# A change to a kernel

A Trainium2 kernel in raw Bass. Each change is traced through the code before it is run; then its result is given, and at the end why.

## The inputs

From the reference program:

~~~python
D_MODEL = 1024
BATCH = 1
SEQ = 256
DEPTH = 2
GLA_HEADS = 4
GLA_DK = 64
GLA_DV = 128
GLA_KEY = GLA_HEADS * GLA_DK
GLA_VAL = GLA_HEADS * GLA_DV
GATE_RANK = 16
GATE_NORMALIZER = 16.0
CHUNK = 64
CONV_CH = 512
CONV_WIDTH = 31
MIX_WIDTH = GLA_VAL + CONV_CH
IN_COLS = 2 * GLA_KEY + 2 * GLA_VAL + GATE_RANK + 2 * CONV_CH
D_FF = 2816
N_EXPERTS = 8
TOP_K = 2
N_DENSE = (DEPTH + 1) // 2
N_MOE = DEPTH // 2
EPS = 1e-6
kernel_name = "hybrid_gla_conformer_moe_trunk"
_drawn_inputs = setup_inputs
def setup_inputs(seed: int = 0) -> dict:
    key = jax.random.key(seed)
    ks = jax.random.split(key, 24)
    f32 = jnp.float32
    nrm = lambda k, s, sc: jax.random.normal(k, s, f32) * sc
    D = D_MODEL
    return {
        "x": jax.random.normal(ks[0], (BATCH, SEQ, D), f32),
        "ln1_w": 1.0 + nrm(ks[1], (DEPTH, D), 0.02),
        "w_in": nrm(ks[2], (DEPTH, D, IN_COLS), D ** -0.5),
        "w_gate_up": nrm(ks[3], (DEPTH, GATE_RANK, GLA_KEY), GATE_RANK ** -0.5),
        "b_gate": nrm(ks[4], (DEPTH, GLA_KEY), 0.1),
        "gla_norm_w": 1.0 + nrm(ks[5], (DEPTH, GLA_DV), 0.02),
        "conv_w": nrm(ks[6], (DEPTH, CONV_WIDTH, CONV_CH), CONV_WIDTH ** -0.5),
        "conv_b": nrm(ks[7], (DEPTH, CONV_CH), 0.02),
        "cn_w": 1.0 + nrm(ks[8], (DEPTH, CONV_CH), 0.02),
        "cn_b": nrm(ks[9], (DEPTH, CONV_CH), 0.02),
        "w_out": nrm(ks[10], (DEPTH, MIX_WIDTH, D), MIX_WIDTH ** -0.5),
        "ln2_w": 1.0 + nrm(ks[11], (DEPTH, D), 0.02),
        "wd_gate": nrm(ks[12], (N_DENSE, D, D_FF), D ** -0.5),
        "wd_up": nrm(ks[13], (N_DENSE, D, D_FF), D ** -0.5),
        "wd_down": nrm(ks[14], (N_DENSE, D_FF, D), D_FF ** -0.5),
        "w_router": nrm(ks[15], (N_MOE, D, N_EXPERTS), D ** -0.5),
        "we_gate": nrm(ks[16], (N_MOE, N_EXPERTS, D, D_FF), D ** -0.5),
        "we_up": nrm(ks[17], (N_MOE, N_EXPERTS, D, D_FF), D ** -0.5),
        "we_down": nrm(ks[18], (N_MOE, N_EXPERTS, D_FF, D), D_FF ** -0.5),
        "final_norm_w": 1.0 + nrm(ks[19], (D,), 0.02),
    }
def setup_inputs(seed=0):
    import zlib
    import numpy as np
    out = dict(_drawn_inputs(seed))
    spreads = {}
    factors = {}
    for name, (base, spread) in spreads.items():
        noise = np.random.default_rng([zlib.crc32(name.encode()), seed]).standard_normal(out[name].shape)
        drawn = base * np.exp(spread * noise) if base else spread * noise
        out[name] = __import__('jax').numpy.asarray(drawn.astype(out[name].dtype))
    for name, factor in factors.items():
        out[name] = (out[name] * factor).astype(out[name].dtype)
    return out
~~~

## The kernel

This version passes the check below. Parts that the changes do not touch are left out, as marked.

~~~python
from contextlib import ExitStack
import concourse.bass as bass
from concourse import mybir
F32 = mybir.dt.float32
F32R = mybir.dt.float32r
I32 = mybir.dt.int32
U8 = mybir.dt.uint8
ALU = mybir.AluOpType
ACT = mybir.ActivationFunctionType
AX = mybir.AxisListType.X
P = 128
UNIT = 2048
# ... lines 13 to 17 left out
def trunk(nc, x, ln1_w, w_in, w_gate_up, b_gate, gla_norm_w, conv_w, conv_b, cn_w, cn_b, w_out,
          ln2_w, wd_gate, wd_up, wd_down, w_router, we_gate, we_up, we_down, final_norm_w, out):
    _, T, D = x.shape
    L, _, IN_COLS = w_in.shape
    RANK, KEY = w_gate_up.shape[1:]
    DV = gla_norm_w.shape[1]
    TAPS, CH = conv_w.shape[1:]
# ... lines 25 to 28 left out
    NE = w_router.shape[2]
    TT, KD, CT, KT = T // P, D // P, CH // P, KEY // P
    HALF = D // 2
    assert (T, D, DK, DV, KEY, L) == (256, 1024, 64, P, 256, 2) and FF % 512 == 256 and NE == 8
# ... lines 33 to 42 left out
    CHUNKS = FF // 256
# ... lines 44 to 55 left out
    EC = FF // 512 + 1
    plan = []
    for c in range(EC):
        parts = 2 if c < EC - 1 else 1
        plan += [("gate", c, p) for p in range(parts)] + [("up", c, p) for p in range(parts)]
# ... lines 61 to 65 left out
    LAST_UNITS = [at["gate", EC - 1, 0], at["up", EC - 1, 0]]
    GATE_END = [at["gate", c, 1] for c in range(EC - 1)] + [LAST_UNITS[1]]
    UP_END = [at["up", c, 1 if c < EC - 1 else 0] for c in range(EC)]
# ... lines 69 to 79 left out
    with ctx:
        def sem(name):
            return ctx.enter_context(nc.semaphore(name))
        def on(stack):
            return lambda name, shape, dt=F32: stack.enter_context(nc.sbuf_tensor(name, shape, dt))
        sb = on(ctx)
        s_raw = ExitStack()
        raw = [on(s_raw)(f"raw{i}", [P, UNIT]) for i in range(RAW)]
        s_raw.close()
        w_lo = [sb(f"w_lo{i}", [P, UNIT], F32R) for i in range(RAW)]
        w_hi = sb("w_hi", [P, RING, UNIT], F32R)
        X = sb("X", [P, TT, D])
# ... lines 92 to 99 stand in the diff
        masks = sb("masks", [P, 8, P], U8)
        taps = sb("taps", [P, L, TAPS, 2])
        ident4 = sb("ident4", [P, 32])
        NPV = KT + 3 * CT + 1
        pv = sb("pv", [P, L * NPV])
        s_gr = ExitStack()
        gr_mem = on(s_gr)("gr_mem", [P, L, 2 * KD * RANK])
        s_gr.close()
        gr_both = sb("gr_both", [P, L, KD, 2, RANK], F32R)
        gr_hi, gr_lo = gr_both[:, :, :, 0, :], gr_both[:, :, :, 1, :]
        wgu = sb("wgu", [2 * RANK, L, KEY])
        rt = sb("rt", [P, KD, NE])
        eps = sb("eps", [P, 1])
        ss = sb("ss", [P, TT])
        rstd = sb("rstd", [P, TT])
        slot_of = sb("slot_of", [P, ITEMS + 1, TT])
        gate_of = sb("gate_of", [P, ITEMS + 1, TT])
        dest_of = sb("dest_of", [P, NE, TT])
        dest_at = sb("dest_at", [P, 2], I32)
        meta = sb("meta", [P, 1 + EXTRA + 1], I32)
        number = sb("number", [P, EXTRA, NE])
        idle = sb("idle", [P, 64])
        s0 = ExitStack()
        sc = on(s0)
        sc("beside_h", [P, TT, D])
        tap_rows = sc("tap_rows", [P, P])
        pv_rows = sc("pv_rows", [P, P])
        gr_raw = sc("gr_raw", [P, L, KD, RANK])
        rt_raw = sc("rt_raw", [P, KD, NE])
# ... lines 129 to 132 left out
        h = on(s1)("h", [P, TT, D])
# ... lines 134 to 162 left out
        dg = sd("dg", [P, 512])
        dact = sd("dact", [P, 512])
        dT_hi = sd("dT_hi", [P, 2, 2, T], F32R)
        dT_lo = sd("dT_lo", [P, 2, 2, T], F32R)
        s3.close()
        s4 = ExitStack()
# ... lines 169 to 176 stand in the diff
        eT_hi = se("eT_hi", [P, 4, P], F32R)
        eT_lo = se("eT_lo", [P, 4, P], F32R)
        sel = se("sel", [P, TT, P], F32R)
        selT = se("selT", [P, T], F32R)
        cur = se("cur", [P, TT])
# ... lines 182 to 188 left out
        before = se("before", [P, P])
# ... lines 190 to 194 left out
        WBS = ctx.enter_context(nc.psum_tensor("WBS", [P, 4, 512], F32))
        WB = [WBS[:, i, :] for i in range(4)]
# ... lines 197 to 203 left out
        hi_ready, lo_ready, unit_used = sem("hi_ready"), sem("lo_ready"), sem("unit_used")
# ... lines 205 to 225 left out
            "dif_ready", "decay_ready", "qkE_ready", "level_done", "level_read"))
        coarse_read = sem("coarse_read")
        o_done, o_squared, o_summed, o_rooted, o_inverted, og_ready, o_gated, o_turned, mix_hi, mix_lo = (sem(s) for s in (
            "o_done", "o_squared", "o_summed", "o_rooted", "o_inverted", "og_ready", "o_gated", "o_turned", "mix_hi", "mix_lo"))
# ... lines 230 to 235 stand in the diff
        logits_done, route_step, lead_exp, choice_ready, places_done, meta_ready, lead_ready = (sem(s) for s in (
            "logits_done", "route_step", "lead_exp", "choice_ready", "places_done", "meta_ready", "lead_ready"))
        cur_ready, sel_ready, gathered, xs_hi_ready, xs_lo_ready = (sem(s) for s in (
            "cur_ready", "sel_ready", "gathered", "xs_hi_ready", "xs_lo_ready"))
# ... lines 240 to 247 left out
        h_rows = nc.dram_tensor("h_rows", [T, D], F32, kind="Internal").ap()
        y_rows = nc.dram_tensor("y_rows", [1 + 2 * T, D], F32, kind="Internal").ap()
# ... lines 250 to 259 left out
        def param(l, at0, count, k=0):
            return slice(L * at0 + count * l + k, L * at0 + count * l + k + 1)
        DVE_CONV = [[(w % 2 if ON_PE[l][0] == 1 else c, c, w) for w in range(TAPS) for c in range(ON_PE[l][0])] for l in range(L)]
        PE_CONV = [[(i, c, h_, q) for i, c in enumerate(ON_PE[l]) for h_ in range(2) for q in range(QS)] for l in range(L)]
        GROUPS_BEFORE = [0, len(ON_PE[0]), len(ON_PE[0]) + len(ON_PE[1])]
        STEPS_BEFORE = [[sum(len([1 for a, _, _ in DVE_CONV[k] if a == chain]) for k in range(l)) for l in range(L + 1)] for chain in range(2)]
# ... lines 266 to 276 stand in the diff
            return n % RAW, n // RAW + 1
        def ring(item):
            return RING if item is None or isinstance(item, int) else MOE_RING
        taps_x = gr_mem[:, 0, 0:L * QS * 24].rearrange("p (l q b) -> p l q b", l=L, q=QS)
        def conv_operand(i):
# ... lines 282 to 284 left out
        def conv_bank(l, i):
            return WB[[3, 2, 3][i] if len(ON_PE[l]) == 3 else [3, 2][i]]
# ... lines 287 to 292 left out
        def _(sp):
# ... lines 294 to 299 left out
            def load(n, src, k):
                slot, _ = slot_use(n)
                if n >= RAW:
                    sp.wait_ge(unit_used, used(n - RAW))
                if n == 0:
                    dst = raw[0][:].rearrange("p (k c) -> p k c", k=k)
                    sp.dma_start(dst[:, 0:k // 2], src[:, 0:k // 2]).then_inc(first_half_raw, 16)
                    sp.dma_start(dst[:, k // 2:], src[:, k // 2:]).then_inc(raw_ready[0], 16)
                    return
                sp.dma_start(raw[slot][:].rearrange("p (k c) -> p k c", k=k), src).then_inc(raw_ready[slot], 16)
            def load_mixer(l):
                for j, name in enumerate(ORDER[l]):
# ... lines 312 to 316 left out
                    if l == 0 and j == 1:
                        small()
                        sp.dma_start(pv_rows[L * NPV:L * NPV + KD, :], ln2_w[1].rearrange("(k p) -> k p", p=P)).then_inc(rows_ready, 16)
# ... lines 320 to 335 left out
            def load_expert(e, item):
                for u, (what, c, part) in enumerate(plan):
                    slot, _ = slot_use(MOE0 + u)
                    sp.wait_ge(unit_used, item * N_FF + (MOE0 + u - RAW + 1))
# ... lines 340 to 342 left out
                    else:
                        w = wg_v if what == "gate" else wu_v
                        if u in LAST_UNITS:
                            ks = slice(4 * LAST_UNITS.index(u), 4 * LAST_UNITS.index(u) + 4)
# ... lines 347 to 352 left out
            sp.wait_ge(unit_used, used(MOE0 - RAW))
# ... lines 354 to 480 left out
        def _(act):
            def hi(n, item=None):
                slot, use = slot_use(n)
                if item is None:
                    act.wait_ge(raw_ready[slot], 16 * use)
                    if n >= RING:
                        act.wait_ge(unit_used, used(n - RING))
                else:
# ... lines 489 to 491 left out
                    act.wait_ge(unit_used, item * N_FF + (n - ring(item) + 1))
# ... lines 493 to 497 left out
            def square(j, t, unread=None):
                act.activation(h[:, t, :] if unread is None else unread, X[:, t, :], ACT.Square, accum_out=ss[:, t:t + 1]).then_inc(squared, 1)
                act.wait_ge(squared, TT * j + t + 1)
                act.activation(rstd[:, t:t + 1], ss[:, t:t + 1], ACT.Sqrt, scale=1.0 / D, bias=eps[:]).then_inc(rooted, 1)
# ... lines 502 to 513 left out
            def after_unit(n):
                act.wait_ge(unit_used, used(n))
            def mixer(l):
# ... lines 517 to 557 left out
                def gates():
                    act.wait_ge(level_done, 9 * l + 7)
                    for g in range(2):
                        after_unit(number_of(l, f"G{g}"))
                        act.activation(og[:, 512 * g:512 * (g + 1)], in_bank(f"G{g}"), ACT.Silu).then_inc(og_ready, 1)
                def head_squares():
                    act.wait_ge(o_done, l + 1)
                    for t in range(TT):
                        act.activation(o_sq[:, 512 * t:512 * (t + 1)], WB[t], ACT.Square).then_inc(o_squared, 1)
# ... lines 567 to 602 left out
                if l == 0:
# ... lines 604 to 631 left out
                    preload(ACT.Silu)
# ... lines 633 to 641 left out
                else:
# ... lines 643 to 669 left out
                    preload(ACT.Silu)
# ... lines 671 to 683 left out
                for t in range(TT):
                    tok = slice(P * t, P * (t + 1))
                    act.wait_ge(c_varied, TT * l + t + 1)
                    act.activation(c_rms[:, tok], WB[SQUARE_BANK[t]][:, 0:P], ACT.Sqrt, scale=1.0 / CH, bias=eps[:]).then_inc(c_rooted, 1)
                preload(ACT.Silu)
                for t in range(TT):
                    act.wait_ge(c_scaled, TT * l + t + 1)
                    for c in range(CT):
                        act.activation(by_tile[t][:, c, :], acc[:, c, P * t:P * (t + 1)], ACT.Silu,
                                       scale=pv[:, param(l, PV_CW, CT, c)], bias=pv[:, param(l, PV_CBB, CT, c)]).then_inc(c_silu, 1)
                    act.wait_ge(c_silu, CT * (TT * l + t + 1))
                    act.activation(t_hi[:, HEADS:HEADS + CT, P * t:P * (t + 1)], by_tile[t], ACT.Copy).then_inc(c_hi, 1)
                hi(b + N_MIX + 1)
            act.dma_start(lnw[0:KD, 0:P], ln1_w[0].rearrange("(k p) -> k p", p=P)).then_inc(first_lnw_ready, 16)
# ... lines 698 to 714 left out
            mixer(0)
            d0 = DENSE0
            seam(1)
            hi(d0 + 2)
# ... lines 719 to 726 stand in the diff
                if c == 0:
                    act.wait_ge(d_turned, 1)
                else:
                    act.wait_ge(dact_ready, c + 1)
                act.activation(dT_hi[:, c % 2].rearrange("p f t -> p (f t)"), YB[:, 0, :] if c == 0 else dact[:], ACT.Copy).then_inc(dT_hi_ready, 1)
            gate_at = [d0] + [d0 + 3 * c - 1 for c in range(1, CHUNKS)]
            down_at = [d0 + 3 * c + 4 for c in range(CHUNKS - 1)] + [d0 + N_FF - 1]
            done = 3
            for c in range(CHUNKS):
                while done < gate_at[c] + RING - d0:
                    hi(d0 + done)
                    done += 1
                dense_gate(c, gate_at[c])
# ... lines 740 to 755 left out
            for g in range(2):
                act.wait_ge(gathered, g + 1)
                act.activation(xs_hi[:, 4 * g:4 * g + 4, :], YB[:, 2 + g, :].rearrange("p (k j) -> p k j", k=4), ACT.Copy).then_inc(
                    [xs_half_ready, xs_hi_ready][g], 1)
            def xs_half(g, count):
                act.wait_ge(xg_turned, count)
                act.activation(xs_hi[:, 4 * g:4 * g + 4, :], WB[2 * g].rearrange("p (k j) -> p k j", k=4), ACT.Copy).then_inc(
                    [xs_half_ready, xs_hi_ready][g], 1)
            def y_part():
                act.activation(y_hi, YB[:, 0:2, :].rearrange("p a c -> p (a c)"), ACT.Copy, scale=slot_gate[:]).then_inc(y_hi_ready, 1)
            def expert(i, prev, stored=True):
                preload(ACT.Silu)
                for u in range(N_FF):
                    if u >= 2:
                        hi(MOE0 + u, i)
                    if u == 2 and prev is not None:
                        act.wait_ge(unit_used, i * N_FF + MOE0)
# ... lines 773 to 779 left out
                    if LAST_UP + 3 == u:
                        act.wait_ge(unit_used, i * N_FF + (MOE0 + LAST_UP + 1))
                        for g in range(2):
                            xs_half(g, i + 1)
                    for c in range(EC):
# ... lines 785 to 788 left out
                        if GATE_END[c] + LATER_BY[c] == u:
                            act.wait_ge(unit_used, i * N_FF + (MOE0 + GATE_END[c] + 1))
                            act.wait_ge(eact_ready, i * EC + (c + 1))
                            w = 512 if c < EC - 1 else 256
                            act.activation(eg[:, 0:w], WB[c % 2][:, 0:w], ACT.Silu).then_inc(egate_ready, 1)
# ... lines 794 to 807 left out
            for half in range(2):
                if half:
                    act.wait_ge(unit_used, (last + 1) * N_FF + MOE0)
                else:
                    act.wait_ge(y_half_done, last + 1)
                act.activation(y_hi[:, HALF * half:HALF * (half + 1)], YB[:, half, :], ACT.Copy, scale=slot_gate[:]).then_inc(end_hi, 1)
# ... lines 814 to 821 left out
        def _(dve):
# ... lines 823 to 829 left out
            def lo_half(n, part):
                slot, _ = slot_use(n)
                cols = slice(1024 * part, 1024 * (part + 1))
# ... lines 833 to 836 left out
            def normalize(j, t):
# ... lines 838 to 846 left out
                dve.scalar_tensor_tensor(out=h[:, t, :], in0=X[:, t, :], scalar=rstd[:, t:t + 1], in1=weights,
                                         op0=ALU.mult, op1=ALU.mult).then_inc(normed, 1)
            def turned(j, t):
                for g in range(2):
                    q = 2 * t + g
                    dst = (slice(None), slice(4 * g, 4 * g + 4), slice(P * t, P * (t + 1)))
# ... lines 853 to 855 left out
            def residual(t):
                dve.tensor_tensor(X[:, t, :], X[:, t, :], YB[:, 2 * t:2 * t + 2, :].rearrange("p a c -> p (a c)"),
                                  ALU.add).then_inc(added, 1)
# ... lines 859 to 869 left out
            def after_unit(n):
                dve.wait_ge(unit_used, used(n))
# ... lines 872 to 875 left out
            def conv_weights(l, i):
# ... lines 877 to 885 left out
                dve.tensor_tensor(conv_operand(i).rearrange("p q b v j -> p q (b v) j"),
                                  ident4[:].unsqueeze(1).unsqueeze(1).broadcast_to(shape),
                                  some.unsqueeze(3).broadcast_to(shape), ALU.mult).then_inc(shift_w_ready, 1)
            def mixer(l):
                b = BASE[l]
                def conv_input(g):
                    dve.wait_ge(cgate_ready, 2 * l + g + 1)
                    dve.wait_ge(pads_ready, 3 * (l + 1) + 1)
                    dve.tensor_tensor(acc[:, 2:4, :] if g else cu[:, :, PAD:], cgate, in_bank(f"CA{g}").rearrange("p (c t) -> p c t", c=2),
                                      ALU.mult).then_inc(cu_ready, 1)
                def add_ahead(i):
                    c = ON_PE[l][i]
                    for h_ in range(2):
                        for j in range(2):
# ... lines 900 to 902 left out
                            dve.tensor_tensor(part, part, conv_bank(l, i)[64 * j + 32:64 * j + 64, T * h_:T * (h_ + 1) - APART],
                                              ALU.add).then_inc(conv_added, 1)
                def sum_groups(g):
# ... lines 906 to 908 left out
                    if g == 0:
                        for chain in range(2):
                            dve.wait_ge(conv_step[chain], STEPS_BEFORE[chain][l + 1])
                        if ON_PE[l][0] == 1:
                            dve.tensor_tensor(acc[:, 0, :], acc[:, 0, :], acc_odd[:], ALU.add).then_inc(odd_added, 1)
                            dve.wait_ge(odd_added, FIRST_BEFORE[l] + 1)
                        dve.wait_ge(conv_grouped, GROUPS_BEFORE[l + 1])
                    dve.tensor_tensor(acc_sum[:, g], acc[:, 2 * g, :], acc[:, 2 * g + 1, :], ALU.add).then_inc(acc_summed, 1)
                done = [0]
                def conv(count):
                    for chain, c, w in DVE_CONV[l][done[0]:done[0] + count]:
                        dst = acc_odd[:] if chain != c else acc[:, c, :]
                        before_it = len([1 for a, _, k in DVE_CONV[l] if a == chain and k < w])
                        if w == 0:
                            dve.wait_ge(cu_ready, 2 * l + c // 2 + 1)
                            dve.tensor_scalar(dst, cu[:, c, 0:T], taps[:, l, 0, c:c + 1],
                                              pv[:, param(l, PV_CB, CT, c)], ALU.mult, ALU.add).then_inc(conv_step[chain], 1)
                        elif before_it == 0:
                            dve.tensor_scalar(dst, cu[:, c, w:w + T], taps[:, l, w, c:c + 1], None, ALU.mult).then_inc(conv_step[chain], 1)
                        else:
                            dve.wait_ge(conv_step[chain], STEPS_BEFORE[chain][l] + before_it)
                            dve.scalar_tensor_tensor(out=dst, in0=cu[:, c, w:w + T], scalar=taps[:, l, w, c:c + 1],
                                                     in1=dst, op0=ALU.mult, op1=ALU.add).then_inc(conv_step[chain], 1)
                    done[0] += count
                def differences(n):
# ... lines 934 to 945 left out
                    dst = Dif.rearrange("p k (b s) -> p (k b) s", s=2 * s)
                    ref = blocks[:, :, s - 1:s].broadcast_to([P, nb, s])
                    dve.tensor_tensor(dst[:, :, 0:s], ref, blocks[:, :, 0:s], ALU.subtract)
                    dve.tensor_tensor(dst[:, :, s:], blocks[:, :, s:], ref, ALU.subtract).then_inc(dif_ready, 1)
                def halves(a, step, s):
                    return bass.AP(a.tensor, a.offset, [list(a.ap[0]), [step + s, 2], [2 * s, KT * T // (2 * s)], [1, s]])
                def decayed(n):
# ... lines 953 to 958 left out
                    dve.tensor_tensor(halves(qkE[n % 2], KT * T, s), halves(qk[:], KT * T, s), halves(Difs[:, n % 2], 0, s),
                                      ALU.mult).then_inc(qkE_ready, 1)
                def head_sums(t):
                    dve.wait_ge(o_squared, TT * l + t + 1)
                    dve.tensor_reduce(o_ss[:, HEADS * t:HEADS * (t + 1)], o_sq[:, 512 * t:512 * (t + 1)].rearrange("p (a c) -> p a c", c=DV),
                                      AX, ALU.add).then_inc(o_summed, 1)
# ... lines 965 to 976 left out
                def head_lo(g):
                    dve.wait_ge(mix_hi, 2 * l + g + 1)
                    dve.scalar_tensor_tensor(out=t_lo[:, 2 * g:2 * g + 2, :].rearrange("p h t -> p (h t)"),
                                             in0=WB[g], scalar=pv[:, param(l, PV_GN, 1)],
                                             in1=t_hi[:, 2 * g:2 * g + 2, :].rearrange("p h t -> p (h t)").bitcast(F32),
                                             op0=ALU.mult, op1=ALU.subtract).then_inc(mix_lo, 1)
                def level_read_out(n):
# ... lines 984 to 989 left out
                    dst, mask = att[:].rearrange("p r a i -> p (r a) i"), masks[:, n - 1:n, :].broadcast_to([P, 4 * TT, P])
                    src = YB[:, bank:bank + 2, :].rearrange("p r (a i) -> p (r a) i", i=P)
                    if s:
                        dst, mask = (a.rearrange("p q (b w) -> p q b w", w=2 * s)[:, :, :, s:] for a in (dst, mask))
                        src = src[:, :, 0:P // 2].rearrange("p q (b w) -> p q b w", w=s)
                    dve.copy_predicated(dst, mask, src).then_inc(level_read, 1)
                if l:
                    lo(b + 4)
                if l == 0:
# ... lines 999 to 1003 left out
                    dve.tensor_tensor(rt[:], rt_raw[:], YB[:, 2, ln_at:ln_at + KD].unsqueeze(2).broadcast_to([P, KD, NE]),
                                      ALU.mult).then_inc(router_ready, 1)
# ... lines 1006 to 1010 left out
                if l == 0:
                    dve.tensor_reduce(ident4[:], ident[:].rearrange("p (s j) -> p j s", s=4), AX, ALU.add).then_inc(ident4_ready, 1)
# ... lines 1013 to 1131 left out
                for t in range(TT):
                    tok = slice(P * t, P * (t + 1))
                    dve.wait_ge(c_summed, TT * l + t + 1)
                    dve.scalar_tensor_tensor(out=acc[:, :, tok], in0=WB[SUM_BANK[t]][:, 0:P].unsqueeze(1).broadcast_to([P, CT, P]),
                                             scalar=-1.0 / CH, in1=acc[:, :, tok], op0=ALU.mult, op1=ALU.add).then_inc(c_centred, 1)
                lo_half(b + 12, 1)
                for t in range(TT):
                    tok = slice(P * t, P * (t + 1))
# ... lines 1140 to 1142 left out
                    dve.tensor_tensor(acc[:, :, tok], acc[:, :, tok], c_rms[:, tok].unsqueeze(1).broadcast_to([P, CT, P]),
                                      ALU.mult).then_inc(c_scaled, 1)
                lo_half(b + 13, 0)
                for t in range(TT):
                    tok = slice(P * t, P * (t + 1))
                    dve.wait_ge(c_hi, TT * l + t + 1)
                    dve.tensor_tensor(t_lo[:, HEADS:HEADS + CT, tok], c_sq.rearrange("p (c t) -> p c t", c=CT)[:, :, tok],
                                      t_hi[:, HEADS:HEADS + CT, tok].bitcast(F32), ALU.subtract).then_inc(c_lo, 1)
# ... lines 1151 to 1156 left out
            dve.tensor_copy(lnw[:, P:P + KD], YB[:, 1, 0:KD]).then_inc(first_lnw_columns, 1)
            normalize(0, 0)
            normalize(0, 1)
            for half, made, ready in ((0, first_half_hi, first_half_lo), (1, hi_ready, lo_ready)):
                if half:
                    turned(0, 0)
                part = slice(UNIT // 2 * half, UNIT // 2 * (half + 1))
# ... lines 1164 to 1166 left out
            dve.wait_ge(small_hi, L)
            for l in range(L):
                dve.tensor_tensor(gr_lo[:, l], gr_raw[:, l], gr_hi[:, l].bitcast(F32), ALU.subtract).then_inc(small_lo, 1)
            lo(1)
            mixer(0)
# ... lines 1172 to 1183 stand in the diff
                                  dT_hi[:, c % 2].rearrange("p f t -> p (f t)").bitcast(F32), ALU.subtract).then_inc(dT_lo_ready, 1)
            gate_at = [d0] + [d0 + 3 * c - 1 for c in range(1, CHUNKS)]
            up_at = [d0 + 1] + [d0 + 3 * c for c in range(1, CHUNKS)]
            done = 3
            for c in range(CHUNKS):
                while done < gate_at[c] + RING - d0:
                    lo(d0 + done)
                    done += 1
                if c == CHUNKS - 1:
                    lo(d0 + done)
# ... lines 1194 to 1199 stand in the diff
                lo(d0 + done)
                done += 1
            seam(2, BASE[1] - 1)
            mixer(1)
            def x_turn(q):
# ... lines 1205 to 1211 left out
            for half in range(2):
                if half:
                    lo(MOE0 + 1)
                    after_unit(MOE0 - 1)
# ... lines 1216 to 1218 left out
                dve.tensor_tensor(part, part, YB[:, 2 + half, :], ALU.add).then_inc([half_added, added][half], 1)
# ... lines 1220 to 1238 left out
            def normalize_half(half):
                cs = slice(HALF * half, HALF * (half + 1))
                dve.scalar_tensor_tensor(out=h[:, 1, cs], in0=X[:, 1, cs], scalar=rstd[:, 1:2], in1=lnw[:, cs],
                                         op0=ALU.mult, op1=ALU.mult).then_inc([half_normed, normed][half], 1)
            normalize_half(0)
            dve.wait_ge(logits_done, 1)
            lg = YB[:, 0, 0:TT * KD * NE].rearrange("p (t e) -> p t e", t=TT)[:, :, 0:NE]
# ... lines 1246 to 1248 left out
            for t in range(TT):
                ins = dve.scalar_tensor_tensor(out=first[:, t, :], in0=lg[:, t, :], scalar=sorted_lg[:, t, 1:2], in1=prefer[:, t, :],
                                               op0=ALU.is_gt, op1=ALU.add)
            step(ins)
            for t in range(TT):
                ins = dve.scalar_tensor_tensor(out=score[:, t, :], in0=lg[:, t, :], scalar=sorted_lg[:, t, 1:2], in1=first[:, t, :],
                                               op0=ALU.is_ge, op1=ALU.mult)
# ... lines 1256 to 1261 left out
            dve.tensor_tensor(lead[:, :, 0], lead[:, :, 5], rstd[:], ALU.mult).then_inc(lead_ready, 1)
# ... lines 1263 to 1265 left out
            step(dve.tensor_tensor(place, YB[:, 1, 0:TT * NE].rearrange("p (t e) -> p t e", t=TT), chosen, ALU.mult))
# ... lines 1267 to 1272 left out
            step(dve.tensor_scalar(score, second, float(T), 1.0, ALU.mult, ALU.add))
            step(dve.tensor_tensor(dest_of[:].rearrange("p e t -> p t e"), score, each(mark[:, :, 0:1]), ALU.add))
            dve.wait_ge(lead_exp, 1)
            step(dve.tensor_scalar(lead[:, :, 2], lead[:, :, 1], 1.0, None, ALU.add))
            step(dve.reciprocal(lead[:, :, 3], lead[:, :, 2]))
            step(dve.tensor_tensor(lead[:, :, 4], lead[:, :, 3], lead[:, :, 1], ALU.mult))
            step(dve.tensor_tensor(first, first, each(lead[:, :, 3:4]), ALU.mult))
            step(dve.tensor_tensor(second, second, each(lead[:, :, 4:5]), ALU.mult))
            step(dve.tensor_tensor(comb, first, second, ALU.add))
# ... lines 1282 to 1296 left out
            def turn_rows(i, stored):
# ... lines 1298 to 1310 left out
                else:
                    dve.tensor_tensor(slot_gate[:], got[:, 1:2], got[:, 3:4], ALU.add).then_inc(selT_ready, 1)
            step(dve.tensor_copy(slot_of[:, 0:NE, :].rearrange("p e t -> p t e"), place))
            step(dve.tensor_copy(gate_of[:, 0:NE, :].rearrange("p e t -> p t e"), comb))
            def y_part(count):
                dve.wait_ge(y_hi_ready, count)
                dve.scalar_tensor_tensor(out=y_lo, in0=YB[:, 0:2, :].rearrange("p a c -> p (a c)"), scalar=slot_gate[:],
                                         in1=y_hi.bitcast(F32), op0=ALU.mult, op1=ALU.subtract).then_inc(y_lo_ready, 1)
            def xs_part(count):
                for g, ready in enumerate((xs_half_ready, xs_hi_ready)):
                    half = slice(4 * g, 4 * g + 4)
                    dve.wait_ge(ready, count)
                    dve.tensor_tensor(xs_lo[:, half, :], WB[2 * g].rearrange("p (k j) -> p k j", k=4),
                                      xs_hi[:, half, :].bitcast(F32), ALU.subtract).then_inc([xs_lo_half_ready, xs_lo_ready][g], 1)
            def add_quad(r, count, bank):
# ... lines 1326 to 1328 left out
                dst = X[:, t, HALF * half:HALF * (half + 1)]
                dve.tensor_tensor(dst, dst, bank, ALU.add).then_inc(quad_added, 1)
            for g, ready in enumerate((xs_half_ready, xs_hi_ready)):
                half = slice(4 * g, 4 * g + 4)
                dve.wait_ge(ready, 1)
                dve.tensor_tensor(xs_lo[:, half, :], YB[:, 2 + g, :].rearrange("p (k j) -> p k j", k=4),
                                  xs_hi[:, half, :].bitcast(F32), ALU.subtract).then_inc([xs_lo_half_ready, xs_lo_ready][g], 1)
            dve.wait_ge(selT_done, 1)
            dve.tensor_copy(picked[:], WB[1][:, 0:3]).then_inc(picked_ready, 1)
# ... lines 1338 to 1342 left out
            def sum_rows(piece):
# ... lines 1344 to 1347 left out
                dve.tensor_tensor(X[:, t, cs], X[:, t, cs], h[:, rank, cs], ALU.add).then_inc(y_summed, 1)
# ... lines 1349 to 1353 left out
            def tables(part):
# ... lines 1355 to 1357 left out
                if part == 0:
                    step(dve.tensor_tensor_scan(rank[:, 0, :], ones[:, 0:NE], over[:, 0, :], 0.0, ALU.mult, ALU.add))
                    step(dve.tensor_tensor(pick, rank[:, 0:1, :].broadcast_to(shape3), number[:], ALU.is_equal))
                    step(dve.tensor_tensor(pick, pick, over[:, 0:1, :].broadcast_to(shape3), ALU.mult))
                if part in (1, 2):
                    table, values = (slot_of, place) if part == 1 else (gate_of, comb)
                    for t in range(TT):
                        ins = dve.tensor_tensor(prod[:, t], values[:, t:t + 1, :].broadcast_to(shape3), pick, ALU.mult)
                    step(ins)
                    step(dve.tensor_reduce(table[:, NE:NE + EXTRA, :].rearrange("p k t -> p t k"), prod, AX, ALU.add))
                if part == 3:
                    step(dve.tensor_scalar(slot_of[:, NE:NE + EXTRA, :], slot_of[:, NE:NE + EXTRA, :], -float(P), None, ALU.add))
                    step(dve.tensor_tensor(prod[:, 0], prefer[:, 0:1, :].broadcast_to(shape3), pick, ALU.mult))
                    step(dve.tensor_reduce(top[:, 0, 4:4 + EXTRA], prod[:, 0], AX, ALU.add))
                if part == 4:
                    step(dve.tensor_scalar(top[:, 0, 4:4 + EXTRA], top[:, 0, 4:4 + EXTRA], -16.0, float(NE), ALU.mult, ALU.add))
                    step(dve.tensor_scalar(meta[:, 1:1 + EXTRA], top[:, 0, 4:4 + EXTRA], float(NE - 1), None, ALU.min))
                    dve.tensor_scalar(meta[:, 0:1], rank[:, 0:1, NE - 1], float(NE - 1), None, ALU.add).then_inc(meta_ready, 1)
            def expert(i, prev, stored=True):
                for u in range(N_FF):
# ... lines 1378 to 1388 left out
                    for c in range(EC):
# ... lines 1390 to 1394 left out
                        if UP_END[c] + LATER_BY[c] == u:
                            dve.wait_ge(egate_ready, i * EC + (c + 1))
                            dve.wait_ge(unit_used, i * N_FF + (MOE0 + UP_END[c] + 1))
                            w = 512 if c < EC - 1 else 256
                            up = WB[2 + c % 2][:, 0:w] if c < EC - 1 else WB[c % 2][:, w:2 * w]
                            dve.tensor_tensor(eact[:, 0:w], eg[:, 0:w], up, ALU.mult).then_inc(eact_ready, 1)
# ... lines 1401 to 1423 left out
            for half in range(2):
                cols = slice(HALF * half, HALF * (half + 1))
                dve.wait_ge(end_hi, half + 1)
                dve.scalar_tensor_tensor(out=y_lo[:, cols], in0=YB[:, half, :], scalar=slot_gate[:], in1=y_hi[:, cols].bitcast(F32),
                                         op0=ALU.mult, op1=ALU.subtract).then_inc(end_lo, 1)
            for n, r in enumerate((0, 1, 2, 3)):
                t, half = divmod(r, 2)
                dve.wait_ge(scattered, last * 4 + (n + 1 if n in (0, 3) else 3))
                dst = X[:, t, HALF * half:HALF * (half + 1)]
                dve.tensor_tensor(dst, dst, WB[r], ALU.add).then_inc(quad_added, 1)
            dve.wait_ge(quad_added, last * 4 + 5)
            dve.tensor_tensor(h[:, 1, HALF:], X[:, 1, HALF:], lnw[:, HALF:], ALU.mult).then_inc(end_scaled, 1)
# ... lines 1436 to 1439 left out
            dve.scalar_tensor_tensor(out=h[:, 1, 0:HALF], in0=X[:, 1, 0:HALF], scalar=rstd[:, 1:2], in1=lnw[:, 0:HALF],
                                     op0=ALU.mult, op1=ALU.mult).then_inc(normed, 1)
        @block.tensor
        def _(pe):
            def unit(n, item=None):
                if item is None:
                    pe.wait_ge(hi_ready, n + 1)
                    pe.wait_ge(lo_ready, n + 1)
                else:
                    pe.wait_ge(hi_ready, item * N_FF + (n + 1))
                    pe.wait_ge(lo_ready, item * N_FF + (n + 1))
                return w_hi[:, hi_slot(n, item), :], w_lo[n % RAW][:]
            def channels_unit(n, bank, between=None):
                hi, lo = (w.rearrange("p (k c) -> p k c", k=KD) for w in unit(n))
                for f in range(2):
                    dst = bank[:, T * f:T * (f + 1)]
                    if f and between is not None:
                        between()
                    for k in range(KD):
                        cols = slice(P * f, P * (f + 1))
# ... lines 1460 to 1465 stand in the diff
                    if k in (0, 4):
                        turned(j, 2 + k // 4)
                    small = both[:, k].rearrange("p a r -> p (a r)")
                    pe.matmul(dst, small, t_hi[:, k, :], start=(k == 0), stop=False)
                    ins = pe.matmul(dst, small, t_lo[:, k, :], start=False, stop=(k == KD - 1))
                return ins
            def tokens_half(n, bank, t, j=None, within=None):
                if n == 0 and t == 0:
                    hi, lo = w_hi[:, hi_slot(0), :].rearrange("p (k c) -> p k c", k=KD), w_lo[0][:].rearrange("p (k c) -> p k c", k=KD)
                else:
                    hi, lo = (w.rearrange("p (k c) -> p k c", k=KD) for w in unit(n))
                dst = bank[:, 256 * t:256 * (t + 1)]
                for k in range(KD):
                    if n == 0 and t == 0 and k == 0:
                        pe.wait_ge(first_half_hi, 1)
                        pe.wait_ge(first_half_lo, 1)
                    if n == 0 and t == 0 and k == 4:
                        unit(n)
                    tok = slice(P * t, P * (t + 1))
                    if k == 5 and within is not None:
                        within()
                    if j is not None and k in (0, 4):
                        turned(j, 2 * t + k // 4)
                    pe.matmul(dst, t_hi[:, k, tok], hi[:, k, :], start=(k == 0), stop=False)
                    pe.matmul(dst, t_hi[:, k, tok], lo[:, k, :], start=False, stop=False)
                    ins = pe.matmul(dst, t_lo[:, k, tok], hi[:, k, :], start=False, stop=(k == KD - 1))
                if t == TT - 1:
                    ins.then_inc(unit_used, 1)
            def tokens_unit(n, bank):
                for t in range(TT):
                    tokens_half(n, bank, t)
            def down_half(n, a_hi, a_lo, k0, t, first=False, last=False, between=None):
                hi, lo = (w.rearrange("p (k c) -> p k c", k=2) for w in unit(n))
                tok = slice(P * t, P * (t + 1))
# ... lines 1500 to 1506 left out
                if t == TT - 1:
                    ins.then_inc(unit_used, 1)
                elif last:
                    ins.then_inc(tile_done, 1)
            def down_unit(n, a_hi, a_lo, k0, first, between=None, late=None):
                hi, lo = (w.rearrange("p (k c) -> p k c", k=2) for w in unit(n))
                for k in range(2):
                    for t in range(TT):
                        tok = slice(P * t, P * (t + 1))
# ... lines 1516 to 1523 left out
                ins.then_inc(unit_used, 1)
            def last_two(j, n, parts):
# ... lines 1526 to 1540 left out
                for i, (a_hi, a_lo, k0) in enumerate(parts):
                    down_half(n + i, a_hi, a_lo, k0, 1, last=(i == 1), between=(lambda: turn_h(j, 0)) if i else None)
            def down_last(n, a_hi, a_lo, k0):
                hi, lo = (w.rearrange("p (k c) -> p k c", k=2) for w in unit(n))
                for half in range(2):
# ... lines 1546 to 1552 left out
                    ins.then_inc([half_done, unit_used][half], 1)
# ... lines 1554 to 1563 left out
            def logits(t, g):
# ... lines 1565 to 1567 left out
                for k in range(4 * g, 4 * g + 4):
                    cols = NE * (KD - k)
# ... lines 1570 to 1573 left out
            def turn_h(j, t):
                pe.wait_ge(normed, TT * j + t + 1)
                for g in range(2):
                    q = 2 * t + g
                    if q == 2 and j:
                        pe.wait_ge(t_lo_ready, 4 * j + 2)
                    for k in range(4):
                        ins = pe.transpose(turn_bank(j, q)[:, P * k:P * (k + 1)], h[:, t, P * (4 * g + k):P * (4 * g + k + 1)], ident[:])
                    ins.then_inc(h_turned, 1)
# ... lines 1583 to 1585 left out
            def mixer(l):
# ... lines 1587 to 1647 left out
                def level(n):
# ... lines 1649 to 1663 left out
                    for place, hp, js, is_ in pairs:
                        for r in range(2):
                            rows = slice(DK * r, DK * (r + 1))
# ... lines 1667 to 1672 left out
                if l == 0:
# ... lines 1674 to 1678 left out
                    pe.transpose(YB[:, 1, 0:KD], lnw[0:KD, 0:P], ident[0:KD, 0:KD]).then_inc(first_lnw_turned, 1)
                    unread_ones(1)
                    pe.wait_ge(first_lnw_columns, 1)
                    for k in range(KD):
# ... lines 1683 to 1685 left out
                    turn_h(0, 0)
                    unread_ones(4)
                    turn_h(0, 1)
                    unread_ones(3)
                tokens_tile("V0", 0, 2 * l)
                if l:
                    tokens_tile("V1", 0, within=lambda: turn_h(2, 1))
# ... lines 1693 to 1737 left out
                def channel_sums(g):
                    pe.wait_ge(acc_summed, 2 * l + g + 1)
                    for t in range(TT):
                        ins = pe.matmul(WB[SUM_BANK[t]][:, 0:P], ones[:], acc_sum[:, g, P * t:P * (t + 1)], start=(g == 0), stop=(g == 1))
                        if g:
                            ins.then_inc(c_summed, 1)
                down_unit(b + N_IN, t_hi, t_lo, 0, True, between=lambda: channel_sums(0), late=lambda: channel_sums(1))
                for t in range(TT):
                    pe.wait_ge(c_squared, TT * l + t + 1)
                    for c in range(CT):
                        ins = pe.matmul(WB[SQUARE_BANK[t]][:, 0:P], ones[:], c_sq[:, T * c + P * t:T * c + P * (t + 1)],
                                        start=(c == 0), stop=(c == CT - 1))
                    ins.then_inc(c_varied, 1)
                down_unit(b + N_IN + 1, t_hi, t_lo, 2, False)
                last_two(2 * l + 1, b + N_IN + 2, [(t_hi, t_lo, HEADS), (t_hi, t_lo, HEADS + 2)])
            def turn_params():
                pe.wait_ge(rows_ready, 16 * 7)
                at0 = 0
                for rows, n in ((tap_rows[:], L * TAPS * 2), (pv_rows[:], L * NPV + KD)):
# ... lines 1757 to 1761 left out
                for l in range(L):
                    ins = pe.transpose(YB[:, 3, n * l:n * (l + 1)], shift_rows[0:n, l, :], ident[0:n, 0:n])
                ins.then_inc(shift_turned, 1)
            pe.wait_ge(pool_step, 4)
# ... lines 1766 to 1779 stand in the diff
                    for f in range(2):
                        for t in range(TT):
# ... lines 1782 to 1788 stand in the diff
                    pe.wait_ge(dT_lo_ready, c)
                    down_unit(n, dT_hi[:, (c - 1) % 2], dT_lo[:, (c - 1) % 2], 0, c == 1)
                    n += 1
            last_two(2, n, [(dT_hi[:, c % 2], dT_lo[:, c % 2], 0) for c in (CHUNKS - 2, CHUNKS - 1)])
            mixer(1)
            def unread(count):
                hi, _ = unit(MOE0, 0)
                for _ in range(count):
                    pe.matmul(WB[0], hi[:, 0:P], hi[:, 0:512], start=True, stop=True)
# ... lines 1798 to 1806 left out
            cols = 6 * TT * NE
            pe.matmul(YB[:, 1, 0:cols], before[:], wide, start=True, stop=False)
            pe.matmul(YB[:, 1, NE:cols], ones[:], wide[:, 0:cols - NE], start=False, stop=True).then_inc(places_done, 1)
            pe.matmul(WB[2][:, 0:NE], ones[:], ch[:, 0, :], start=True, stop=False)
            pe.matmul(WB[2][:, 0:NE], ones[:], ch[:, 1, :], start=False, stop=True).then_inc(counts_done, 1)
            unread(3)
            def gather(g, bank):
                for k in range(4):
                    cs = slice(P * (4 * g + k), P * (4 * g + k + 1))
# ... lines 1816 to 1818 left out
            def scatter(r, bank):
                t, half = divmod(r, 2)
                cs = slice(HALF * half, HALF * (half + 1))
                tok = slice(P * t, P * (t + 1))
                pe.matmul(bank, selT[:, tok], y_hi[:, cs], start=True, stop=False)
                pe.matmul(bank, selT[:, tok], y_lo[:, cs], start=False, stop=True).then_inc(scattered, 1)
# ... lines 1825 to 1835 left out
            for t in range(TT):
                ins = pe.matmul(WB[1][:, 0:3], sel[:, t, :].bitcast(F32), mark[:, t, :], start=(t == 0), stop=(t == TT - 1))
            ins.then_inc(selT_done, 1)
            def expert(i, prev, stored=True):
                for u, (what, c, part) in enumerate(plan):
# ... lines 1841 to 1843 left out
                    hi, lo = unit(MOE0 + u, i)
                    if what != "down":
                        k0 = 4 * (LAST_UNITS.index(u) if u in LAST_UNITS else part)
                        hi, lo = (w.rearrange("p (k c) -> p k c", k=4) for w in (hi, lo))
                        bank = WB[(0 if what == "gate" or u in LAST_UNITS else 2) + c % 2]
                        for k in range(4):
                            start, stop = k0 + k == 0, k0 + k == KD - 1
                            pe.matmul(bank, xs_hi[:, k0 + k, :], hi[:, k, :], start=start, stop=False)
                            pe.matmul(bank, xs_hi[:, k0 + k, :], lo[:, k, :], start=False, stop=False)
                            ins = pe.matmul(bank, xs_lo[:, k0 + k, :], hi[:, k, :], start=False, stop=stop)
# ... lines 1854 to 1873 left out
                    ins.then_inc(unit_used, 1)
# ... lines 1875 to 1929 left out
~~~

## The check

Each version is built for the chip and then run in the instruction-level simulator with its race detector on. The run must end, and the outputs must be finite and agree with the reference within bounds. A version can fail by a data race, a semaphore race, a deadlock, NaN or inf, wrong values, a read of memory that it has not written, or a refusal by the build. The simulator fills memory that was never written with NaN and refuses most reads of bytes that still belong to an earlier tile.

## Change 1, to the kernel above

~~~diff
--- before.py
+++ after.py
@@ -92,8 +92,8 @@
         s_t = ExitStack()
         t_mem = on(s_t)("t_mem", [P, 2, KD * T])
         s_t.close()
-        t_hi = sb("t_hi", [P, KD, T], F32R)
-        t_lo = sb("t_lo", [P, KD, T], F32R)
+        t_both = sb("t_both", [P, 2, KD, T], F32R)
+        t_hi, t_lo = t_both[:, 0], t_both[:, 1]
         lnw = sb("lnw", [P, D])
         ident = sb("ident", [P, P])
         ones = sb("ones", [P, P])
@@ -169,8 +169,8 @@
         se = on(s4)
         se("beside_h4", [P, TT, D])
         xg = se("xg", [P, D])
-        xs_hi, y_hi = (t_hi[:].rearrange("p a b -> p (a b)")[:, D * k:D * (k + 1)] for k in range(2))
-        xs_lo, y_lo = (t_lo[:].rearrange("p a b -> p (a b)")[:, D * k:D * (k + 1)] for k in range(2))
+        xs_hi, y_hi = (t_hi.rearrange("p a b -> p (a b)")[:, D * k:D * (k + 1)] for k in range(2))
+        xs_lo, y_lo = (t_lo.rearrange("p a b -> p (a b)")[:, D * k:D * (k + 1)] for k in range(2))
         xs_hi, xs_lo = (a.rearrange("p (k j) -> p k j", j=P) for a in (xs_hi, xs_lo))
         eg = se("eg", [P, 512])
         eact = se("eact", [P, 512])
@@ -230,6 +230,7 @@
         c_summed, c_centred, c_squared, c_varied, c_rooted, c_inverted, c_scaled, c_silu, c_hi, c_lo = (sem(s) for s in (
             "c_summed", "c_centred", "c_squared", "c_varied", "c_rooted", "c_inverted", "c_scaled", "c_silu", "c_hi", "c_lo"))
         dgate_ready, dact_ready, dT_hi_ready, dT_lo_ready = (sem(s) for s in ("dgate_ready", "dact_ready", "dT_hi_ready", "dT_lo_ready"))
+        dgate_summed, dup_summed = sem("dgate_summed"), sem("dup_summed")
         counts_done, xs_half_ready, xs_lo_half_ready = sem("counts_done"), sem("xs_half_ready"), sem("xs_lo_half_ready")
         y_half_done, end_hi, end_lo, end_scaled, end_root = (sem(s) for s in ("y_half_done", "end_hi", "end_lo", "end_scaled", "end_root"))
         d_turned, half_normed = sem("d_turned"), sem("half_normed")
@@ -266,11 +267,13 @@
         FIRST_BEFORE = [0, int(len(ON_PE[0]) == 3)]
         IN_BANK = {"V0": 0, "V1": 3, "CA0": 1, "CB0": 2, "CA1": 1, "CB1": 2, "G0": 0, "G1": 1}
         SUM_BANK, SQUARE_BANK = [0, 1], [2, 3]
-        TURN_BANKS = [[0, 1, 2, 3], [0, 1, 1, 3], [0, 1, 1, 2], [0, 1, 2, 3]]
+        TURN_BANKS = [[0, 1, 2, 3], [0, 1, 2, 3], [0, 1, 1, 2], [0, 1, 2, 3]]
         def in_bank(name):
             return YB[:, 2 + "QK".index(name), :] if name in "QK" else WB[IN_BANK[name]]
         def turn_bank(j, q):
             return WB[TURN_BANKS[j][q]]
+        def dense_banks(up):
+            return WBS[:, 0:2, :] if up else WBS[:, 2:4, :]
         def o_banks(k):
             return WBS[:, k:k + 2, :].rearrange("p a c -> p (a c)")
         def slot_use(n):
@@ -719,8 +722,8 @@
             def dense_gate(c, n):
                 after_unit(n)
                 if c:
-                    act.wait_ge(dact_ready, c)
-                act.activation(dg[:], WB[c % 2][:], ACT.Silu).then_inc(dgate_ready, 1)
+                    act.wait_ge(dgate_summed, c)
+                act.activation(dg[:], dg[:] if c else WB[0], ACT.Silu).then_inc(dgate_ready, 1)
             def dense_turn(c, n_free):
                 if n_free is not None:
                     after_unit(n_free)
@@ -1172,12 +1175,20 @@
             d0 = DENSE0
             seam(1, DENSE0 - 1, behind_first=lambda: lo_half(DENSE0 + 1, 1))
             lo(d0 + 2)
+            def sum_parts(dst, banks):
+                return dve.tensor_reduce(dst[:].rearrange("p (f t) -> p f t", f=2), banks.rearrange("p f (a t) -> p f t a", a=2), AX, ALU.add)
+            def dense_gate(c, n):
+                after_unit(n)
+                dve.wait_ge(dact_ready, c)
+                sum_parts(dg, dense_banks(0)).then_inc(dgate_summed, 1)
             def dense_act(c, n):
                 after_unit(n)
-                dve.wait_ge(dgate_ready, c + 1)
                 if c:
                     dve.wait_ge(dT_lo_ready, c)
-                dve.tensor_tensor(dact[:], dg[:], WB[2 + c % 2][:], ALU.mult).then_inc(dact_ready, 1)
+                    sum_parts(dact, dense_banks(1)).then_inc(dup_summed, 1)
+                    dve.wait_ge(dup_summed, c)
+                dve.wait_ge(dgate_ready, c + 1)
+                dve.tensor_tensor(dact[:], dg[:], dact[:] if c else WB[1], ALU.mult).then_inc(dact_ready, 1)
             def dense_turn(c):
                 dve.wait_ge(dT_hi_ready, c + 1)
                 dve.tensor_tensor(dT_lo[:, c % 2].rearrange("p f t -> p (f t)"), YB[:, 0, :] if c == 0 else dact[:],
@@ -1194,6 +1205,8 @@
                     done += 1
                 if c == 4:
                     conv_weights(1, 0)
+                if c:
+                    dense_gate(c, gate_at[c])
                 dense_act(c, up_at[c])
                 dense_turn(c)
             while done < N_FF + 4:
@@ -1460,6 +1473,14 @@
                         pe.matmul(dst, lo[:, k, cols], t_hi[:, k, :], start=(k == 0), stop=False)
                         pe.matmul(dst, hi[:, k, cols], t_hi[:, k, :], start=False, stop=False)
                         ins = pe.matmul(dst, hi[:, k, cols], t_lo[:, k, :], start=False, stop=(k == KD - 1))
+                ins.then_inc(unit_used, 1)
+            def dense_unit(n, banks):
+                hi, lo = (w.rearrange("p (k c) -> p k c", k=KD) for w in unit(n))
+                for f in range(2):
+                    cols = slice(P * f, P * (f + 1))
+                    for k in range(KD):
+                        pe.matmul(banks[:, f, :], hi[:, k, cols], t_both[:, :, k, :], start=(k == 0), stop=False)
+                        ins = pe.matmul(banks[:, f, 0:T], lo[:, k, cols], t_hi[:, k, :], start=False, stop=(k == KD - 1))
                 ins.then_inc(unit_used, 1)
             def narrow(dst, both, j):
                 for k in range(KD):
@@ -1766,14 +1787,14 @@
             mixer(0)
             n = DENSE0
             tokens_half(n, WB[0], 0, 1)
-            tokens_half(n + 1, WB[2], 0, within=lambda: turn_h(1, 1))
+            tokens_half(n + 1, WB[1], 0, within=lambda: turn_h(1, 1))
             tokens_half(n, WB[0], 1, 1)
-            tokens_half(n + 1, WB[2], 1)
+            tokens_half(n + 1, WB[1], 1)
             n += 2
             for c in range(1, CHUNKS):
                 if c >= 2:
-                    pe.wait_ge(dact_ready, c - 1)
-                channels_unit(n, WB[c % 2])
+                    pe.wait_ge(dgate_summed, c - 1)
+                dense_unit(n, dense_banks(0))
                 if c == 1:
                     pe.wait_ge(added, TT)
                     pe.wait_ge(dact_ready, 1)
@@ -1782,7 +1803,11 @@
                             ins = pe.transpose(YB[:, 0, T * f + P * t:T * f + P * (t + 1)],
                                                dact[:, 256 * t + P * f:256 * t + P * (f + 1)], ident[:])
                     ins.then_inc(d_turned, 1)
-                channels_unit(n + 1, WB[2 + c % 2])
+                if c == 1:
+                    pe.wait_ge(dact_ready, 1)
+                else:
+                    pe.wait_ge(dup_summed, c - 1)
+                dense_unit(n + 1, dense_banks(1))
                 n += 2
                 if c < CHUNKS - 1:
                     pe.wait_ge(dT_hi_ready, c)
~~~

### Trace

1. Hunks, in order.
   - `t_hi`/`t_lo` become two slices of `t_both` [P, 2, KD, T] F32R; total bytes are unchanged.
   - `xs_*`/`y_*` views drop `[:]`, because `t_hi` is now an access pattern.
   - New semaphores `dgate_summed`, `dup_summed`.
   - `TURN_BANKS[1]` goes from [0,1,1,3] to [0,1,2,3]; `dense_banks` gives WB 0-1 for up and 2-3 for gate.
   - ACT `dense_gate`: for c > 0, waits on `dgate_summed` and applies Silu to `dg` in place; c = 0 reads WB[0].
   - DVE: adds `sum_parts` and `dense_gate`, and rewrites `dense_act`.
   - DVE loop: calls `dense_gate(c, gate_at[c])` after the unit loads and `conv_weights`.
   - PE: adds `dense_unit`, which streams hi and lo of the activations together into 512 columns.
   - PE dense loop: the first up bank is WB[1]; waits become `dgate_summed` and `dup_summed`.

2. Arithmetic of `dense_unit`. `t_both[:, :, k, :]` is [P, 2, 256], so 512 columns, the one-bank limit. `hi` times both parts fills columns 0:512, and `lo` times `t_hi` adds to columns 0:256. The first matmul, k = 0, has start set over the whole bank, and the second has start False on columns whose bits are set, so it accumulates. Adding the halves gives hi·t_hi + lo·t_hi + hi·t_lo, the three products of `channels_unit`. Columns 256:512 never receive a `stop=True` matmul. The Trainium skill's PSUM page says the last flag has no observable effect, and the existing `places` pair also leaves columns 0:NE without one before they are read. Values are right.

3. Operands of `sum_parts`. `banks.rearrange("p f (a t) -> p f t a", a=2)` is [P, 2, 256, 2], and the reduce over X yields [P, 2, 256], matching `dst` (512 columns as f, t). It has one PSUM input and an fp32 SBUF output, so it is legal. In `dense_act` the c = 0 multiply has one PSUM input, WB[1]; for c > 0 both inputs are SBUF tensors starting at partition 0.

4. First banks. Do the turned banks collide with the first up unit? `turn_h(1, 0)` uses banks 0 and 1. `tokens_half(n, WB[0], 0, 1)` calls `turned(1, 0)` at k = 0 and `turned(1, 1)` at k = 4, before WB[1] is written. The body of PE's `turned` is left out; its place before reads of the turned `t_hi` and `t_lo` implies the copies are finished. `turn_h(1, 1)` then writes banks 2 and 3, and `tokens_half(n, WB[0], 1, 1)` passes `turned` for q = 2 and 3 before the c = 1 gate unit writes 2 and 3. Closed on that reading.

5. Bank reuse in the loop.
   - c = 1: the up unit overwrites WB 0-1 after `dact_ready` >= 1, which follows both the ACT read of WB[0] (through `dgate_ready` 1) and the DVE read of WB[1].
   - c = 2: gate waits `dgate_summed` >= 1, supplied by DVE `dense_gate(1)`; up waits `dup_summed` >= 1, supplied by `dense_act(1)`.
   - c = 10 (CHUNKS = 11 for a width of 2816): the values are 9 and 9.
   
   Every read of a bank pair precedes its next write.

6. `dg` and `dact`. DVE's sum into `dg` at chunk c waits `dact_ready` >= c, so the previous multiply has read it. ACT's in-place Silu waits `dgate_summed` >= c, and the multiply waits `dgate_ready` >= c + 1. The sum into `dact` waits `dT_lo_ready` >= c, which follows `dT_hi_ready` c and, for chunk 0, `d_turned`. The same-engine read after write is covered by `dve.wait_ge(dup_summed, c)`. No race is left.

7. Can the new ACT wait form a cycle? ACT formerly needed only the gate unit and `dact_ready` >= c. It now needs DVE's work inside the same iteration c, so whatever DVE does before `dense_gate(c)` must not need ACT work issued after ACT's `dense_gate(c)`.

8. Middle trip, c = 5: `gate_at[5]` = d0 + 14. Both engines convert units while `done < 14 + RING`, so DVE's last `lo` there is unit d0 + 13 + RING, and ACT's `hi` for it is issued in ACT's own while loop before `dense_gate(5)`. That `hi` waits for the use of unit d0 + 13, which PE runs before gate 5. At c = 4, `conv_weights(1, 0)` also stands before the sum; its inputs are partly left out, and nothing printed ties it to ACT's chunk 4.

9. Last trip, c = 10: `gate_at[10]` = d0 + 29. Both while loops stop with `done` = 29 + RING. DVE then runs `if c == CHUNKS - 1: lo(d0 + done)`, an extra unit d0 + 29 + RING, before `dense_gate(10, ...)`. A low part is the raw weight minus `w_hi`, so it needs ACT's `hi` of that same unit. ACT's printed order is its while loop, which ends at d0 + 28 + RING, then immediately `dense_gate(c, gate_at[c])`. The loop does not issue that extra `hi` first.

10. Values at that point: ACT sits at `act.wait_ge(dgate_summed, 10)` with the count at 9. DVE sits in the extra `lo`, waiting for a high part that ACT would issue only later. The tenth increment is DVE's `sum_parts(dg, ...)`, behind that `lo`. PE finishes gate 10 (its wait is `dgate_summed` >= 9) and cannot help. In the earlier version ACT's `dense_gate(10)` needed `dact_ready` >= 10 from chunk 9, so ACT could pass on to the extra `hi`.

11. Could the left-out lines after ACT's `dense_gate` put the extra `hi` earlier? They would have to run it in iteration 9, ahead of the printed while loop's own bound. That `hi` waits for the use of unit d0 + 29, since `act.wait_ge(unit_used, used(n - RING))`. The natural place is therefore after `dense_gate(10)`, which waits for that same unit, and before the last turn, whose `dact_ready` 11 follows the extra `lo` on DVE. The exact line is not printed, so some doubt stays.

12. Remaining: `last_two(2, ...)` and `TURN_BANKS[2]` reuse banks 0-2 after the last `dT` parts, which follow both sums. No second fault is found.

13. Forecast. Races, PSUM sums and shapes close. The cycle at c = 10 between ACT's `dgate_summed` wait and DVE's extra `lo` holds on every schedule once reached, given the printed loop bounds. The expected failure is a deadlock in the last dense chunk; the reservation is the unseen position of ACT's extra `hi`.

Verdict before the run: it deadlocks (chance of passing: 27 in 100).

### Result

The version deadlocked.

~~~text
DeadlockException: Deadlock detected!
simulate(): machine quiescent with 11 timeline(s) still parked — deadlock:
  Core 0: DVE waits for ACT, ACT waits for DVE.
  The program has branches, so an instruction said to be still to come may never run.
  Core 0: DVE is stuck at I-3722 (TensorTensor, kernel.py:832): hi_ready (Sem123) is 49 and must be >= 50. ACT I-1643 (Activation, kernel.py:496) would add 1, but comes 2 instructions after I-1640, where ACT is stuck; 308 more instructions would add to it.
  Core 0: ACT is stuck at I-1640 (Activation, kernel.py:726): dgate_summed (Sem208) is 9 and must be >= 10. DVE I-3725 (TensorReduce, kernel.py:1179) would add 1, but comes 2 instructions after I-3722, where DVE is stuck.
  Core 0: PL is stuck at I-1121 (Memset, kernel.py:412): added (Sem144) is 2 and must be >= 4. DVE I-3737 (TensorTensor, kernel.py:860) would add 1, but comes 9 instructions after I-3722, where DVE is stuck; 3 more instructions would add to it.
  Core 0: PE is stuck at I-7345 (EventSemaphore, just before kerne
~~~

## Trying a fix

Steps 9 and 10 found this cycle: DVE's extra `lo` waits for `hi_ready` 50 with 49, while ACT's Silu waits for `dgate_summed` 10 with 9. The sum at kernel.py:1179 must precede that `lo`; the PE line is cut off.

~~~diff
--- before.py
+++ after.py
@@ -1201,11 +1201,11 @@
                     lo(d0 + done)
                     done += 1
-                if c == CHUNKS - 1:
-                    lo(d0 + done)
-                    done += 1
                 if c == 4:
                     conv_weights(1, 0)
                 if c:
                     dense_gate(c, gate_at[c])
+                if c == CHUNKS - 1:
+                    lo(d0 + done)
+                    done += 1
                 dense_act(c, up_at[c])
                 dense_turn(c)
~~~

The last sum needs only PE's gate unit and `dact_ready` 10, both available before the extra `lo`. It frees ACT's Silu and the `hi` two instructions later, so DVE can convert the unit. No count changes, and the order in the other chunks stays. The remaining risk is a fault in the left-out seam or in later bank reuse that the deadlock hid; nine chunks already passed the new sums. Chance of passing: 88 in 100.

The patched version passed the check.

The run confirms the order for c = 10 and the later phases, but not on a chip, where the patched version was not run. The patch cures the fault: it adds no wait and gives up no part of the change. "must precede that `lo`" is too strong: issuing ACT's extra `hi`, whose line is left out, before its Silu would likely also break the cycle, since both wait for the same unit's use.

## Why change 1 failed

The deciding rule comes from the code: a wait holds back everything later in that engine's stream. Before the change, ACT's last Silu waited for its unit and for a `dact_ready` count given in chunk 9, so ACT could pass on to the `hi` that the extra `lo` needs. The Trainium skill's hang page lists unsatisfiable semaphore waits as a usual cause of a kernel-level hang, so a chip would likely hang too (not run).

The trace in hindsight. The forecast of a deadlock was right, and by the true cause: steps 9 and 10 hold and decided it. Step 11 inferred the place of ACT's extra `hi` from left-out lines; the message bears it out. Step 4 relied on the unseen body of PE's `turned`, and step 12 on left-out parts of `last_two`. The deadlock kept the turns of step 12 from being reached, since DVE stopped before the residual adds ahead of them; PE may already have entered `last_two`, as its line is cut off. The patched version keeps the same lines and passed.

To carry over. When a change makes one engine wait for work newly placed on another, check every trip, the special first and last ones included: nothing queued ahead of that new work may need, directly or through another engine, something the waiting engine issues after its wait.
